# A change to a kernel

A Trainium2 kernel in raw Bass. Each change is traced through the code before it is run; then its result is given, and at the end why.

## The inputs

From the reference program:

~~~python
D_MODEL = 2048
BATCH = 1
SEQ = 256
DEPTH = 1
DEC_BATCH = 1
DEC_SEQ = 32
PAST_LEN = 128
CHUNK = 64
HEAD_DIM = 64
H_A = 12
KV_A = 4
H_IDX = 8
D_IDX = 64
TOPK_MAX = 256
H_B = 10
KV_B = 2
WINDOW = 128
B_PREV = WINDOW // CHUNK
H_C = 10
C_PREV = 8
C_REACH = C_PREV * CHUNK
C_MAX_REL = 256
D_MIX = (H_A + H_B + H_C) * HEAD_DIM
D_FF = 5504
N_BUCKETS = 32
T5_MAX_DIST = 1024
EPS = 1e-6
NEG = -1e30
ATTN_SCALE = HEAD_DIM ** -0.5
IDX_SCALE = (H_IDX * D_IDX) ** -0.5
SPLIT_WIDTHS = (H_A * HEAD_DIM, KV_A * HEAD_DIM, KV_A * HEAD_DIM, H_IDX * D_IDX, D_IDX, H_IDX,
                H_B * HEAD_DIM, KV_B * HEAD_DIM, KV_B * HEAD_DIM,
                H_C * HEAD_DIM, H_C * HEAD_DIM, H_C * HEAD_DIM)
D_IN = sum(SPLIT_WIDTHS)
kernel_name = 'hybrid_streaming_encoder_step'
_drawn_inputs = setup_inputs
def setup_inputs(seed: int = 0) -> dict:
    key = jax.random.key(seed)
    ks = jax.random.split(key, 20)
    nrm = lambda k, shape, s: jax.random.normal(k, shape, jnp.float32) * s
    n_b = min(WINDOW, PAST_LEN)
    n_c = min(C_REACH, PAST_LEN)
    return {
        'x_prompt': nrm(ks[0], (BATCH, SEQ, D_MODEL), 1.0),
        'x_sample': nrm(ks[1], (DEC_BATCH, DEC_SEQ, D_MODEL), 1.0),
        'cache_a_k': nrm(ks[2], (DEPTH, DEC_BATCH, PAST_LEN, KV_A, HEAD_DIM), 1.0),
        'cache_a_v': nrm(ks[3], (DEPTH, DEC_BATCH, PAST_LEN, KV_A, HEAD_DIM), 1.0),
        'cache_a_kidx': nrm(ks[4], (DEPTH, DEC_BATCH, PAST_LEN, D_IDX), 1.0),
        'cache_b_k': nrm(ks[5], (DEPTH, DEC_BATCH, n_b, KV_B, HEAD_DIM), 1.0),
        'cache_b_v': nrm(ks[6], (DEPTH, DEC_BATCH, n_b, KV_B, HEAD_DIM), 1.0),
        'cache_c_k': nrm(ks[7], (DEPTH, DEC_BATCH, n_c, H_C, HEAD_DIM), 1.0),
        'cache_c_v': nrm(ks[8], (DEPTH, DEC_BATCH, n_c, H_C, HEAD_DIM), 1.0),
        'w_in': nrm(ks[9], (DEPTH, D_MODEL, D_IN), D_MODEL ** -0.5),
        'w_out': nrm(ks[10], (DEPTH, D_MIX, D_MODEL), D_MIX ** -0.5),
        'qk_norm': 1.0 + nrm(ks[11], (DEPTH, 6, HEAD_DIM), 0.01),
        'sinks': nrm(ks[12], (DEPTH, H_B), 0.5),
        'c_rel_bias': nrm(ks[13], (DEPTH, 2 * C_MAX_REL + 1, H_C), 0.1),
        't5_rel_bias': nrm(ks[14], (N_BUCKETS, H_A + H_B), 0.1),
        'norm_gains': 1.0 + nrm(ks[15], (DEPTH, 3, D_MODEL), 0.01),
        'w_ffn_gate': nrm(ks[16], (DEPTH, 2, D_MODEL, D_FF), D_MODEL ** -0.5),
        'w_ffn_up': nrm(ks[17], (DEPTH, 2, D_MODEL, D_FF), D_MODEL ** -0.5),
        'w_ffn_down': nrm(ks[18], (DEPTH, 2, D_FF, D_MODEL), D_FF ** -0.5),
    }
def setup_inputs(seed=0):
    import zlib
    import numpy as np
    out = dict(_drawn_inputs(seed))
    spreads = {}
    factors = {'qk_norm': 5.254, 'sinks': 8.0, 'c_rel_bias': 7.729, 't5_rel_bias': 4.903}
    for name, (base, spread) in spreads.items():
        noise = np.random.default_rng([zlib.crc32(name.encode()), seed]).standard_normal(out[name].shape)
        drawn = base * np.exp(spread * noise) if base else spread * noise
        out[name] = __import__('jax').numpy.asarray(drawn.astype(out[name].dtype))
    for name, factor in factors.items():
        out[name] = (out[name] * factor).astype(out[name].dtype)
    return out
~~~

## The kernel

This version passes the check below. Parts that the changes do not touch are left out, as marked.

~~~python
from contextlib import ExitStack
import numpy as np
import concourse.bass as bass
from concourse import mybir
ALU = mybir.AluOpType
ACT = mybir.ActivationFunctionType
AX_X = mybir.AxisListType.X
F32 = mybir.dt.float32
F32R = mybir.dt.float32r
P = 128
HD = 64
CHUNK = 64
H_A, KV_A, H_IDX, H_B, KV_B, H_C = 12, 4, 8, 10, 2, 10
# ... lines 14 to 19 left out
VEC = 3 * P
# ... lines 21 to 32 left out
        self.name, self.strips, self.tiles, self.n0, self.ld0 = name, strips, tiles, n0, ld0
        self.more = more
def plan_phases(d_tiles, f_tiles):
    phases, n, ld = [], 0, 0
# ... lines 37 to 49 left out
            add("prep", 11, d_tiles)
# ... lines 51 to 53 left out
    for a, b in zip(phases, phases[1:]):
        a.next = b
    phases[-1].next = None
# ... lines 57 to 72 stand in the diff
    o_qa = 0
# ... lines 74 to 86 left out
    with ctx:
        def sb(name, shape, dt=F32, scope=ctx):
            return scope.enter_context(nc.sbuf_tensor(name, shape, dt))
        def sem(name):
            return ctx.enter_context(nc.semaphore(name))
# ... lines 92 to 102 left out
        ident = sb("ident", [P, P])
# ... lines 104 to 108 left out
        qk_cols = sb("qk_cols", [P, 6])
# ... lines 110 to 120 left out
        KEYS = T_P + PAST + T_S
# ... lines 122 to 128 stand in the diff
        with ExitStack() as scope:
            xrow = sb("xrow", [P, 3, D], F32, scope)
        with ExitStack() as scope:
            g_act = sb("g_act", [P, NT], F32, scope)
            g_sig = sb("g_sig", [P, NT], F32, scope)
# ... lines 134 to 140 stand in the diff
        z_v = sb("z_v", [P, NT])
# ... lines 142 to 145 left out
        key_hi, key_lo = o_hi[:, 5, :], o_lo[:, 5, :]
# ... lines 147 to 163 stand in the diff
        bias_rev = [sb(f"bias_rev{s}", [P, 2, T_P]) for s in range(2)]
# ... lines 165 to 170 left out
        einv = [sb(f"einv{s}", [P, 2]) for s in range(2)]
# ... lines 172 to 187 stand in the diff
        ld_half = [sem("wo_half_strip_loaded0"), sem("wo_half_strip_loaded1")]
# ... lines 189 to 191 left out
        evac = sem("product_read")
        part_used = sem("wo_strip_half_multiplied")
        x_in = [sem(f"x_loaded{c}") for c in range(4)]
# ... lines 195 to 201 stand in the diff
        start_tr = sem("start_transposed")
        start_cp = sem("start_copied")
        vec_out = sem("bias_vectors_stored")
# ... lines 205 to 220 left out
        m_done = sem("misc_bank_written")
        m_free = sem("misc_bank_read")
        sq_rdy = sem("squares_ready")
        rinv_rdy = sem("inverse_norm_ready")
        qk_rdy = sem("key_tile_normalized")
# ... lines 226 to 246 left out
# ... lines 247 to 263 stand in the diff
        block = ctx.enter_context(nc.Block())
        bank_start = psum[2:7]
        TURNED = 1 + DT
        TOK = [slice(P, 2 * P), slice(0, P), slice(T_P, NT)]
# ... lines 268 to 274 stand in the diff
            return (ph.n0 + s) % 2
# ... lines 276 to 287 left out
        def bodies(eng, ph, body, peel_first=False, strips=2):
# ... lines 289 to 308 left out
        misc_no, norm_no, kout_no, vout_no = {}, {}, {}, {}
# ... lines 310 to 316 stand in the diff
                    norm_no[it] = len(norm_no)
# ... lines 318 to 321 left out
        PREP_MISC = range(1 + 1, at)
# ... lines 323 to 331 stand in the diff
            kt, z, g = {"ka0": (kt_a[:, 0, :], z_prep[:, 0, :], 1), "ka1": (kt_a[:, 1, :], z_prep[:, 1, :], 1),
# ... lines 333 to 336 left out
        PAIR_TILE = {"c": 11, "b": 6}
        phase = {p.name: p for p in phases if p.name not in ("up", "down")}
        def set_squares(b, which):
            return b * 3 + (which + 1)
# ... lines 341 to 349 left out
        def run_sums(v):
            if v < 2 or v % 3 == 1 or v > 9:
# ... lines 352 to 358 stand in the diff
# ... lines 359 to 388 left out
        def _(sp):
# ... lines 390 to 423 left out
            for ph in phases:
                if ph.name in ("up", "down"):
                    first = 1 if ph.n0 == 0 else 0
                    if first:
# ... lines 428 to 433 left out
# ... lines 434 to 449 stand in the diff
# ... lines 450 to 465 left out
                else:
# ... lines 467 to 476 left out
                    for half in range(2):
                        for s in range(2):
# ... lines 479 to 483 left out
                            else:
                                wo_a_heads(sp, ph, s, col, ld_wo[s])
# ... lines 486 to 493 stand in the diff
# ... lines 494 to 497 left out
        def _(pe):
# ... lines 499 to 509 left out
            def strip(ph, j, s, rhs, when=None, part=(0, None)):
                n = strip_no(ph, j, s)
                a, b = part[0], part[1] or ph.tiles
                if a == 0 and not (isinstance(n, int) and n < 2):
                    pe.wait_ge(evac, n - 1)
                if a < 8:
                    if a == 0:
                        pe.wait_ge(lo_rdy, n * 2 + 1)
                    mm = products(ph, j, s, rhs, range(a, min(b, 8)), n, 0, ph.tiles - 1, when)
                if b > 8:
                    if a <= 8:
                        pe.wait_ge(lo_rdy, n * 2 + 2)
                    mm = products(ph, j, s, rhs, range(max(a, 8), b), n, 0, ph.tiles - 1, when)
                if b == ph.tiles:
                    mm.then_inc(used, 1)
# ... lines 525 to 559 left out
            def turn_rows(m, tile, sample0):
                misc_begin(m)
                for t in range(2):
                    pe.transpose(misc_bank(m)[:, t * P:(t + 1) * P], tile[:, t * P:(t + 1) * P], ident[:, :])
                pe.transpose(misc_bank(m)[0:T_S, 2 * P:3 * P], tile[:, sample0:sample0 + T_S], ident[:, :]).then_inc(m_done, 1)
            def settled():
                pe.sem_inc(pe_passed, 1)
# ... lines 567 to 610 left out
            def attention(body, turn, piece, sums):
# ... lines 612 to 624 left out
                def pv(u):
                    p, r = divmod(u, 3)
                    if u == 0:
                        pe.wait_ge(m_free, turn + 1)
# ... lines 629 to 631 left out
# ... lines 632 to 638 stand in the diff
# ... lines 639 to 653 left out
            def last_bodies():
# ... lines 655 to 719 left out
                for v in range(14):
                    piece(v)
                    if v == 0:
                        pe.wait_ge(evac, phase["a"].n0)
# ... lines 724 to 731 stand in the diff
# ... lines 732 to 747 left out
            def prep_items(step):
                for it in PREP_ITEMS.get(step, []):
                    if it[0] == "n":
                        head_sum(misc_no[it], norm_no[it])
                    elif it[0] == "v":
# ... lines 753 to 763 stand in the diff
                        misc_begin(misc_no[it])
                        pe.wait_ge(evac, phase["prep"].n0 + 5)
# ... lines 766 to 780 left out
            def start_slot(n):
                last = n - len(bank_start)
                if last == 0:
                    pe.wait_ge(start_cp, 1)
                elif 0 < last < TURNED:
                    pe.wait_ge(hlo_rdy, last)
                return bank_start[n % len(bank_start)]
            def turn_x(k, plain):
# ... lines 789 to 798 left out
                mm.then_inc(start_tr, 1)
            def keep_warm(count):
# ... lines 801 to 827 stand in the diff
            for k in range(AHEAD):
# ... lines 829 to 841 stand in the diff
                return when
            gated = 0
            for ph in phases:
# ... lines 845 to 865 left out
                elif ph.name == "down":
                    last = ph.tiles - 1
                    def gu_when(k, g=gated, last=last):
                        if k == 0:
# ... lines 870 to 901 stand in the diff
# ... lines 902 to 907 left out
                elif ph.name == "cb":
# ... lines 909 to 911 left out
                    def cb_body(i, ph=ph):
# ... lines 913 to 919 stand in the diff
                elif ph.name == "a":
                    last_bodies()
        def v_place(name):
# ... lines 923 to 927 left out
            cols = slice(t * P, (t + 1) * P)
# ... lines 929 to 941 stand in the diff
            def split(at, halves=(0, 1)):
# ... lines 943 to 988 left out
            def set_deviation(m, b, keys, pairs):
# ... lines 990 to 1002 left out
                act.activation(sd[0:T_S, c0:c1], misc_bank(m)[0:T_S, c0:c1], ACT.Sqrt, bias=eps[0:T_S, :]).then_inc(m_free, 1)
            def place_v(m, v, cols):
# ... lines 1005 to 1016 stand in the diff
# ... lines 1017 to 1039 left out
            def prep_items(step):
                for it in PREP_ITEMS.get(step, []):
                    if it[0] == "n":
                        z, done = {"ka0": (0, 6), "ka1": (1, 7), "kb": (8, 10)}[it[1]]
                        squares(z_prep[:, z, :], phase["prep"].n0 + done)
                        deviation(misc_no[it], norm_no[it])
# ... lines 1046 to 1053 stand in the diff
                        act.wait_ge(m_done, misc_no[it] + 1)
                        act.activation(w_tok[:, 0:2, :], misc_bank(misc_no[it])[:, 0:2 * H_IDX].rearrange("p (t c) -> p t c", t=2), ACT.Copy)
                        act.activation(w_tok[0:T_S, 2, :], misc_bank(misc_no[it])[0:T_S, 2 * H_IDX:3 * H_IDX], ACT.Copy).then_inc(m_free, 1)
# ... lines 1057 to 1066 left out
            def attention_pairs(body, turn, splits, tiles, sums):
                U = body * 6
                for j in range(4):
                    if j == 0:
                        act.wait_ge(v_out, body * 32 + VOUT_PREP * 32)
# ... lines 1072 to 1078 stand in the diff
                        copy_t(U, 2 * j - 2)
# ... lines 1080 to 1087 left out
            def last_bodies():
                for v in range(14):
                    j, k = divmod(v, 3)
                    if v == 0:
# ... lines 1092 to 1098 stand in the diff
                    if scored:
# ... lines 1100 to 1139 left out
            for ph in phases:
# ... lines 1141 to 1167 left out
                elif ph.name == "down" or ph.name == "wo":
                    index = 1 if ph.name == "down" else 2
# ... lines 1170 to 1184 stand in the diff
                                split(following(ph, j, s))
# ... lines 1186 to 1199 left out
                            if h_after:
                                act.wait_ge(evac, strip_no(ph, j, s) + 1)
# ... lines 1202 to 1215 stand in the diff
# ... lines 1216 to 1222 left out
                elif ph.name == "cb":
                    for t in range(4):
                        split(following(ph, t // 2, t % 2))
                        prep_items(11 + t)
# ... lines 1227 to 1233 stand in the diff
                        body(i)
# ... lines 1235 to 1242 stand in the diff
# ... lines 1243 to 1285 left out
            def set_inverses(m, b, keys, pairs):
# ... lines 1287 to 1290 left out
                dve.reciprocal(q_scale[0:T_S, c0:c1], sd[0:T_S, NT + c0:NT + c1]).then_inc(scale_rdy, 1)
                if keys:
                    dve.reciprocal(rinv[:, :], sd[:, 0:NT]).then_inc(kinv_rdy, 1)
# ... lines 1294 to 1299 stand in the diff
                    ins.then_inc(qk_rdy, 1)
# ... lines 1301 to 1374 left out
            def last_bodies():
# ... lines 1376 to 1380 left out
                def scales(m, p, body):
                    set_inverses(m, body, False, (p,))
                def whole(j, t):
                    dve.wait_ge(qn_rdy, j * 2 + (9 + t))
                    read(phase["a"].n0 + j * 2 + t, buf(phase["a"], t), z_q[t][:, :]).then_inc(evac, 1)
                for v in range(12):
# ... lines 1387 to 1396 stand in the diff
# ... lines 1397 to 1454 left out
            for tile, value in ((mean_d[:, :], 1.0 / D), (eps[:, :], EPS), (mean_hd[:, :], 0.0),
# ... lines 1456 to 1462 stand in the diff
                ins = dve.tensor_copy(dst, bank_start[turned % len(bank_start)][rows, src_cols])
                if last:
                    ins.then_inc(start_cp, 1)
# ... lines 1466 to 1485 left out
            def first_pair():
# ... lines 1487 to 1498 left out
                dve.wait_ge(evac, 2)
                dve.tensor_tensor(g_act[:, :], sqx[:, :], rstd[:, :], ALU.mult).then_inc(g_scaled, 1)
                dve.tensor_tensor(u_act[:, :], sd_x[:, :], rstd[:, :], ALU.mult).then_inc(rstd_rdy, 1)
# ... lines 1502 to 1515 stand in the diff
# ... lines 1516 to 1545 left out
                elif ph.name in ("down", "wo"):
# ... lines 1547 to 1555 left out
                    def body(j, ph=ph, index=index, factor=factor, h_after=h_after, final=final):
                        for s in range(2):
# ... lines 1558 to 1562 left out
# ... lines 1563 to 1569 stand in the diff
                                dve.scalar_tensor_tensor(dst[:, 0:P], bank_w[buf(ph, s)][:, 0:P], factor, xT[:, d, 0:P], ALU.mult, ALU.add)\
# ... lines 1571 to 1580 stand in the diff
# ... lines 1581 to 1621 left out
                elif ph.name == "cb":
# ... lines 1623 to 1628 left out
                    def body(i, ph=ph):
                        n = i * 4 + ph.n0
                        m = i * MISC_CB + (MISC_CB0 - MISC_CB)
                        def whole(t):
# ... lines 1633 to 1636 left out
                            else:
                                dve.wait_ge(m_done, m + 1)
# ... lines 1639 to 1645 stand in the diff
# ... lines 1646 to 1650 left out
# ... lines 1651 to 1678 stand in the diff
                    pool.wait_ge(s_add, body * 6 + (3 * p - 3))
                    settled()
                pool.dma_start(bias_rev[p][:, :, :], win[kind][at]).then_inc(bias_ld[p], 16)
# ... lines 1682 to 1724 left out
            def store_v(m, v, cols, prompt, sample, first):
                pool.wait_ge(m_free, m + 1)
# ... lines 1727 to 1742 stand in the diff
# ... lines 1743 to 1746 left out
            for step in range(5, 15):
# ... lines 1748 to 1753 left out
                for it in PREP_ITEMS[step]:
# ... lines 1755 to 1761 stand in the diff
                    key_squares(b, b * 4 + (cb.n0 + 1))
# ... lines 1763 to 1794 left out
_INS = ["x_prompt", "x_sample", "cache_a_k", "cache_a_v", "cache_a_kidx", "cache_b_k", "cache_b_v", "cache_c_k", "cache_c_v",
        "w_in", "w_out", "qk_norm", "sinks", "c_rel_bias", "t5_rel_bias", "norm_gains", "w_ffn_gate", "w_ffn_up", "w_ffn_down"]
def kernel(**inputs):
# ... lines 1798 to 1800 left out
    arrays, args = {}, []
    def add_input(name, a):
# ... lines 1803 to 1822 stand in the diff
~~~

## The check

Each version is built for the chip and then run in the instruction-level simulator with its race detector on. The run must end, and the outputs must be finite and agree with the reference within bounds. A version can fail by a data race, a semaphore race, a deadlock, NaN or inf, wrong values, a read of memory that it has not written, or a refusal by the build. The simulator fills memory that was never written with NaN and refuses most reads of bytes that still belong to an earlier tile.

## Change 1, to the kernel above

~~~diff
--- before.py
+++ after.py
@@ -57,16 +57,17 @@
     return phases
 def encoder_step(nc, xp, xs, cak, cav, caki, cbk, cbv, cck, ccv, w_in, w_out, qk_norm, sinks, c_bias, t5_bias,
                  gains, w_gate, w_up, w_down, onehot,
-                 yp, ys, pak, pav, paki, pbk, pbv, pck, pcv, sak, sav, saki, sbk, sbv, sck, scv):
+                 yt, pak, pav, paki, pbk, pbv, pck, pcv, sak, sav, saki, sbk, sbv, sck, scv):
     T_P, D = xp.shape[1:]
     T_S = xs.shape[1]
-    PAST = cak.shape[2]
+    PAST = cav.shape[2]
     D_IN = w_in.shape[2]
     D_FF = w_gate.shape[3]
     NT = T_P + T_S
     DT, FT = D // P, D_FF // P
     assert T_P == 2 * P and T_S == 32 and PAST == P and w_out.shape[1] == 16 * P
-    assert cbk.shape[2] == P and cck.shape[2] == P
+    assert cbv.shape[2] == P and ccv.shape[2] == P
+    C_ROW = c_bias.shape[1]
     K_P, K_S = T_P // 4, (PAST + T_S) // 4
     phases = plan_phases(DT, FT)
     thirds = [p.more["size"] for p in phases if p.name == "up"][:3]
@@ -122,7 +123,6 @@
         kt_a = sb("kt_a", [P, 2, KEYS])
         kt_b = sb("kt_b", [P, KEYS])
         kt_i = sb("kt_i", [P, KEYS])
-        kt_c = sb("kt_c", [P, KEYS])
         kc_cache = sb("kc_cache", [P, 5, P])
         v_a = sb("v_a", [P, 4, 2 * P])
         v_b = sb("v_b", [P, 4, P])
@@ -134,7 +134,6 @@
             u_act = sb("u_act", [P, NT], F32, scope)
             gu = sb("gu", [P, NT], F32, scope)
             y_t = [sb(f"y_t{s}", [P, NT], F32, scope) for s in range(2)]
-            y_rows = sb("y_rows", [P, 2, 3, P], F32, scope)
         z_prep = sb("z_prep", [P, 10, NT])
         z_q = [sb(f"z_q{s}", [P, NT]) for s in range(2)]
         z_k = sb("z_k", [P, NT])
@@ -147,17 +146,12 @@
         sd = sb("sd", [P, NT + 12])
         rinv = sb("rinv", [P, NT])
         v_c = sb("v_c", [P, 4, P])
-        k_rows = sb("k_rows", [P, 3, P])
+        kt_c = sb("kt_c", [P, KEYS])
+        vec_t5 = sb("vec_t5", [H_A + H_B, VEC])
         with ExitStack() as scope:
-            flip = sb("flip", [P, P], F32, scope)
             gain_rows = sb("gain_rows", [3 * DT, P], F32, scope)
-            qk_rows = sb("qk_rows", [6, P], F32, scope)
             t5_rows = sb("t5_rows", [T5_BUCKETS, H_A + H_B], F32, scope)
             hot = sb("hot", [T5_BUCKETS, VEC], F32, scope)
-            c_rows = sb("c_rows", [P, 3, H_C], F32, scope)
-            cache_rows = sb("cache_rows", [P, 9, P], F32, scope)
-            vec_t5 = sb("vec_t5", [H_A + H_B, VEC], F32, scope)
-            vec_c = sb("vec_c", [H_C, VEC], F32, scope)
         s_buf = [sb(f"s_buf{s}", [P, 2, T_P]) for s in range(2)]
         s_buf += [z_prep[:, 0:2, 0:T_P], z_prep[:, 2:4, 0:T_P]]
         p_t = [sb(f"p_t{r}", [P, 4, P]) for r in range(3)]
@@ -172,16 +166,13 @@
         q_scale = sb("q_scale", [P, 12])
         w_tok = sb("w_tok", [P, 3, H_IDX])
         top8 = sb("top8", [P, 8])
-        CACHE_TILES = [(cache_rows[:, 0, :], kt_a[:, 0, T_P:T_P + PAST]), (cache_rows[:, 1, :], kt_a[:, 1, T_P:T_P + PAST]),
-                       (cache_rows[:, 2, :], kt_i[:, T_P:T_P + PAST]), (cache_rows[:, 3, :], kt_b[:, T_P:T_P + PAST])]
-        CACHE_TILES += [(cache_rows[:, 4 + i, :], kc_cache[:, i, :]) for i in range(5)]
         psum = [ctx.enter_context(nc.psum_tensor(f"bank{b}", [P, 512], F32)) for b in range(8)]
         bank_w = psum[0:2]
         bank_s = psum[2:4]
         bank_t = psum[4:6]
         bank_o = psum[6]
         bank_m = psum[7]
-        vec_dram = nc.dram_tensor("bias_vectors", (H_A + H_B + H_C, VEC), F32, kind="Internal").ap()
+        vec_dram = nc.dram_tensor("bias_vectors", (H_A + H_B, VEC), F32, kind="Internal").ap()
         ld = [sem("strip_loaded0"), sem("strip_loaded1")]
         ld_pool = [sem("wo_a_heads_loaded0"), sem("wo_a_heads_loaded1")]
         ld_wo = [sem("wo_strip_loaded0"), sem("wo_strip_loaded1")]
@@ -195,7 +186,7 @@
         xs_in = sem("x_sample_loaded")
         gains_in = sem("gains_loaded")
         small_in = sem("small_inputs_loaded")
-        cache_in = sem("cache_rows_loaded")
+        cache_in = sem("key_caches_loaded")
         vcache_in = sem("v_cache_loaded")
         pool_built = sem("pool_constants_cleared")
         consts = sem("constants_built")
@@ -247,17 +238,14 @@
         kc_rdy = sem("c_key_cache_placed")
         vc_ld = sem("c_value_cache_loaded")
         v_out = sem("v_rows_stored")
-        k_out = sem("k_rows_stored")
+        k_out = sem("keys_stored")
         misc_out = sem("cache_tails_stored")
         iq_done = sem("index_products_done")
         irelu = sem("index_relu_done")
         iacc = sem("index_scores_summed")
         mask_rdy = sem("selection_ready")
-        y_tr = sem("y_transposed")
-        y_cp = sem("y_copied")
         y_out = [sem("y_stored0"), sem("y_stored1")]
         y_half = sem("last_y_first_rows_ready")
-        ys_cp = sem("last_y_copied_by_vector")
         pe_passed = sem("narrow_product_begins")
         pool_passed = sem("pool_passed_wait")
         dve_link = sem("vector_step")
@@ -268,7 +256,7 @@
         ROWS = [P, P, T_S]
         NKEY = [T_P, P, PAST + T_S]
         KEY0 = [0, 0, T_P]
-        CONSTS = 3
+        CONSTS = 2
         def strip_no(ph, j, s):
             return j * 2 + (ph.n0 + s)
         def buf(ph, s):
@@ -310,7 +298,7 @@
         at = 1 + 1
         for step in range(5, 15):
             for it in PREP_ITEMS[step]:
-                if it[0] in "nvkws":
+                if it[0] in "nvws":
                     misc_no[it] = at
                     at += 1
                 if it[0] == "n":
@@ -323,9 +311,9 @@
         def misc_bank(m):
             return bank_o if isinstance(m, int) and m in PREP_MISC and m % 2 == 0 else bank_m
         KEY_NORMS = len(norm_no)
-        MISC_CB, MISC_CB0 = 3, at
+        MISC_CB, MISC_CB0 = 2, at
         MISC_A0 = MISC_CB0 + 4 * MISC_CB
-        MISC_A1 = MISC_A0 + 3
+        MISC_A1 = MISC_A0 + 2
         MISC_END = MISC_A1 + 2 * 2 + 1
         VOUT_PREP, KOUT_PREP = len(vout_no), len(kout_no)
         def norm_source(name):
@@ -352,7 +340,7 @@
                 return None
             p = 1 if v % 3 == 0 else 0
             body = 4 + v // 3 if p else 5 + v // 3
-            return MISC_A0 + 2 + (body - 5) * 2 + p, body, p
+            return MISC_A0 + 1 + (body - 5) * 2 + p, body, p
         def run_tile(body, p):
             return (PAIR_TILE["b"] if p else PAIR_TILE["c"]) + 4 if body == 4 else body - 5 + 3 * p
         def run_strip(x):
@@ -434,16 +422,15 @@
                         load_x(3)
                         load(ph, 0, 1)
                         for c in range(2):
-                            sp.dma_start(qk_rows[:, c * HD:(c + 1) * HD], qk_norm[0]).then_inc(small_in, 16)
+                            sp.dma_start(qk_cols[c * HD:(c + 1) * HD, :], qk_norm).then_inc(small_in, 16)
                         sp.dma_start(t5_rows[:, :], t5_bias).then_inc(small_in, 16)
                         sp.dma_start(hot[:, :], onehot).then_inc(small_in, 16)
-                        sp.dma_start(c_rows[:, :, :], c_bias[0, 0:VEC].rearrange("(b p) h -> p b h", p=P)).then_inc(small_in, 16)
                         sp.dma_start(sink_rows[:, :, :].rearrange("p a b -> p (a b)"), bass.AP(sinks.tensor, 0, [[0, P], [1, H_B]])).then_inc(small_in, 16)
-                        sp.dma_start(cache_rows[:, 0:2, :].rearrange("p t c -> p (t c)"), cak[0, 0].rearrange("t h d -> t (h d)")).then_inc(cache_in, 16)
+                        sp.dma_start(kt_a[:, :, T_P:T_P + PAST], cak.rearrange("(t p) k -> p t k", p=P)).then_inc(cache_in, 16)
                         for c in range(2):
-                            sp.dma_start(cache_rows[:, 2, c * HD:(c + 1) * HD], caki[0, 0]).then_inc(cache_in, 16)
-                        sp.dma_start(cache_rows[:, 3, :], cbk[0, 0].rearrange("t h d -> t (h d)")).then_inc(cache_in, 16)
-                        sp.dma_start(cache_rows[:, 4:9, :].rearrange("p t c -> p (t c)"), cck[0, 0].rearrange("t h d -> t (h d)")).then_inc(cache_in, 16)
+                            sp.dma_start(kt_i[c * HD:(c + 1) * HD, T_P:T_P + PAST], caki).then_inc(cache_in, 16)
+                        sp.dma_start(kt_b[:, T_P:T_P + PAST], cbk).then_inc(cache_in, 16)
+                        sp.dma_start(kc_cache[:, :, :], cck.rearrange("(t p) k -> p t k", p=P)).then_inc(cache_in, 16)
                         sp.dma_start(v_a[:, 2, :], cav[0, 0].rearrange("t h d -> t (h d)")).then_inc(vcache_in, 16)
                         sp.dma_start(v_b[:, 2, :], cbv[0, 0].rearrange("t h d -> t (h d)")).then_inc(vcache_in, 16)
                     with sp.Fori(first, ph.strips // 2) as j:
@@ -486,8 +473,8 @@
                                 wo_tiles(sp, ph, s, col, (H_A, H_A + 5), 6, 8, ld_wo[s])
                     with sp.Fori(3, ph.strips // 2) as j:
                         wo_loads(j)
-            sp.wait_ge(ys_cp, 1)
-            sp.dma_start(yp[0, P:2 * P, (DT - 1) * P:DT * P], y_rows[:, 1, 1, :]).then_inc(y_out[1], 16)
+            sp.wait_ge(evac, phases[-1].n0 + DT)
+            sp.dma_start(yt[(DT - 1) * P:DT * P, P:NT], y_t[1][:, P:NT]).then_inc(y_out[1], 16)
         WO_LOADS, WO_A_LOADS = 7, 4
         WO_EARLY = 3 * WO_LOADS - 1
         def wo_landed(j):
@@ -632,7 +619,6 @@
                 turn_rows(turn, z_v, T_P)
                 sc(0)
                 sc(1)
-                turn_rows(turn + 1, kt_c, T_P + PAST)
                 piece(1)
                 sc(2)
                 sc(3)
@@ -724,8 +710,6 @@
                         turn_rows(MISC_A0, z_v, T_P)
                     for g in run_scored(v):
                         sc(g)
-                    if v == 0:
-                        turn_rows(MISC_A0 + 1, kt_c, T_P + PAST)
                     for g in run_outputs(v):
                         pv(g)
                     for g in run_scored(v - 1):
@@ -753,11 +737,6 @@
                         tile, strips = {"va0": (2, 8), "va1": (3, 9), "vb": (9, 11)}[it[1]]
                         pe.wait_ge(evac, phase["prep"].n0 + strips)
                         turn_rows(misc_no[it], z_prep[:, tile, :], T_P)
-                    elif it[0] == "k":
-                        kt = {"ka0": kt_a[:, 0, :], "ka1": kt_a[:, 1, :], "ki": kt_i, "kb": kt_b}[it[1]]
-                        if it[1] != "ki":
-                            pe.wait_ge(qk_rdy, norm_no[("n", it[1])] + 1)
-                        turn_rows(misc_no[it], kt, T_P + PAST)
                     elif it[0] == "s":
                         set_sums(misc_no[it], set_squares(0, 2), True, (0, 1))
                     elif it[0] == "w":
@@ -801,27 +780,16 @@
                 for _ in range(count):
                     pe.matmul(bank_m[:, :], warm[:, 0:P], warm, start=True, stop=True)
             def turn_others():
-                pe.wait_ge(small_in, 16 * 6)
+                pe.wait_ge(small_in, 16 * 5)
                 b = start_slot(TURNED)
-                pe.transpose(b[:, 0:6], qk_rows[:, :], ident[0:6, 0:6]).then_inc(start_tr, 1)
-                b = start_slot(TURNED + 1)
                 pe.matmul(b[0:H_A + H_B, 0:VEC], t5_rows[:, :], hot[:, :], start=True, stop=True).then_inc(start_tr, 1)
-                b = start_slot(TURNED + 2)
-                for blk in range(3):
-                    c0 = (2 - blk) * P
-                    pe.matmul(b[0:H_C, c0:c0 + P], c_rows[:, blk, :], flip[:, :], start=True, stop=True)
                 pe.wait_ge(cache_in, 16 * 5)
-                pe.transpose(b[:, 3 * P:4 * P], CACHE_TILES[8][0], ident[:, :]).then_inc(start_tr, 1)
-                for half in range(2):
-                    b = start_slot(TURNED + 3 + half)
-                    for i in range(4):
-                        mm = pe.transpose(b[:, i * P:(i + 1) * P], CACHE_TILES[4 * half + i][0], ident[:, :])
-                    mm.then_inc(start_tr, 1)
             pe.wait_ge(warm_rdy, 1)
-            keep_warm(9)
+            keep_warm(8)
             pe.wait_ge(consts, CONSTS)
             pe.wait_ge(gains_in, 16)
             pe.transpose(start_slot(0)[:, 0:3 * DT], gain_rows[:, :], ident[0:3 * DT, 0:3 * DT]).then_inc(start_tr, 1)
+            keep_warm(2)
             AHEAD = 9
             pe.wait_ge(xs_padded, 2)
             pe.wait_ge(xs_in, 16)
@@ -829,13 +797,6 @@
                 turn_x(k, True)
             for i in range(8):
                 pe.matmul(bank_m[:, 0:NT // 4], warm[:, 0:P], warm[:, 0:NT // 4], start=True, stop=True)
-            def turn_y(ph, k, s):
-                pe.wait_ge(evac, k + (ph.n0 + 1))
-                if not (isinstance(k, int) and k < 2):
-                    pe.wait_ge(y_cp, k - 1)
-                for t in range(2):
-                    pe.transpose(bank_t[s][:, t * P:(t + 1) * P], y_t[s][:, t * P:(t + 1) * P], ident[:, :])
-                pe.transpose(bank_t[s][0:T_S, 2 * P:3 * P], y_t[s][:, T_P:NT], ident[:, :]).then_inc(y_tr, 1)
             def h_when(index):
                 def when(k):
                     pe.wait_ge(hlo_rdy, DT * index + k + 1)
@@ -870,32 +831,9 @@
                             pe.wait_ge(gul_rdy, g + last)
                         if k == last:
                             pe.wait_ge(gul_rdy, g + last + 1)
-                    final = ph.next is None
-                    def down_end(ph, j, when):
-                        strip(ph, j, 0, gu_rhs, when)
-                        turn_y(ph, j * 2 - 1, 1)
-                        strip(ph, j, 1, gu_rhs, when, part=(0, 8))
-                        turn_y(ph, j * 2, 0)
-                        strip(ph, j, 1, gu_rhs, when, part=(8, None))
-                        pe.wait_ge(y_half, 1)
-                        pe.wait_ge(y_cp, DT - 2)
-                        pe.transpose(bank_t[1][:, 0:P], y_t[1][:, 0:P], ident[:, :]).then_inc(y_tr, 1)
-                        pe.wait_ge(evac, ph.n0 + DT)
-                        pe.transpose(bank_o[:, P:2 * P], y_t[1][:, P:2 * P], ident[:, :])
-                        pe.transpose(bank_o[0:T_S, 2 * P:3 * P], y_t[1][:, T_P:NT], ident[:, :]).then_inc(y_tr, 1)
-                    def down_body(j, ph=ph, when=gu_when, final=final):
-                        strip(ph, j, 0, gu_rhs, when)
-                        if final and not (isinstance(j, int) and j == 0):
-                            turn_y(ph, j * 2 - 1, 1)
-                        strip(ph, j, 1, gu_rhs, when)
-                        if final:
-                            turn_y(ph, j * 2, 0)
-                    if final:
-                        down_body(0)
-                    with pe.Fori(1 if final else 0, ph.strips // 2 - (1 if final else 0)) as j:
-                        down_body(j)
-                    if final:
-                        down_end(ph, ph.strips // 2 - 1, gu_when)
+                    with pe.Fori(0, ph.strips // 2) as j:
+                        strip(ph, j, 0, gu_rhs, gu_when)
+                        strip(ph, j, 1, gu_rhs, gu_when)
                     gated += ph.tiles
                 elif ph.name == "prep":
                     strip(ph, 0, 0, h_rhs, h_when(1))
@@ -913,7 +851,7 @@
                         m = i * MISC_CB + (MISC_CB0 - MISC_CB)
                         pe.wait_ge(evac, i * 4 + ph.n0)
                         attention(i - 1, m, lambda j: strip(ph, i * 2 + j // 2, j % 2, h_rhs),
-                                  (m + 2, set_squares(i, 2), True, (0, 1)))
+                                  (m + 1, set_squares(i, 2), True, (0, 1)))
                     cb_body(1)
                     with pe.Fori(2, 5) as i:
                         cb_body(i)
@@ -929,13 +867,13 @@
             flat = lambda x: x[0, 0].rearrange("t h d -> t (h d)")[:, cols]
             return v_a, cols, flat(pav), flat(sav), 0
         def k_place(name):
-            flat = lambda x: x[0, 0].rearrange("t h d -> t (h d)")
             if name == "ki":
-                return paki[0, 0], saki[0, 0], 0, HD
+                return kt_i[0:HD, :], paki, saki, 0
             if name == "kb":
-                return flat(pbk), flat(sbk)[P - T_S:P], 1, P
-            cols = slice(int(name[2]) * P, (int(name[2]) + 1) * P)
-            return flat(pak)[:, cols], flat(sak)[:, cols], 0, P
+                return kt_b, pbk, sbk[:, P - T_S:P], P
+            t = int(name[2])
+            rows = slice(t * P, (t + 1) * P)
+            return kt_a[:, t, :], pak[rows, :], sak[rows, :], 0
         @block.scalar
         def _(act):
             act.dma_start(gain_rows[:, :], gains[0].rearrange("g (k p) -> (g k) p", p=P)).then_inc(gains_in, 16)
@@ -1005,12 +943,6 @@
                 act.wait_ge(m_done, m + 1)
                 act.activation(v[:, 0:2, cols], misc_bank(m)[:, 0:2 * P].rearrange("p (t c) -> p t c", t=2), ACT.Copy)
                 act.activation(v[0:T_S, 3, cols], misc_bank(m)[0:T_S, 2 * P:3 * P], ACT.Copy).then_inc(m_free, 1)
-            def place_k(m, kout):
-                act.wait_ge(m_done, m + 1)
-                if not (isinstance(kout, int) and kout == 0):
-                    act.wait_ge(k_out, kout * 32)
-                act.activation(k_rows[:, 0:2, :], misc_bank(m)[:, 0:2 * P].rearrange("p (t c) -> p t c", t=2), ACT.Copy)
-                act.activation(k_rows[0:T_S, 2, :], misc_bank(m)[0:T_S, 2 * P:3 * P], ACT.Copy).then_inc(m_free, 1)
             def exps(U, u, sink, sign=1.0):
                 b, r = u % 2, u % 3
                 m, n, slot = ROWS[r], NKEY[r], s_slot(U, u)
@@ -1046,8 +978,6 @@
                     elif it[0] == "v":
                         v, cols, _, _, _ = v_place(it[1])
                         place_v(misc_no[it], v, cols)
-                    elif it[0] == "k":
-                        place_k(misc_no[it], kout_no[it])
                     elif it[0] == "s":
                         set_deviation(misc_no[it], 0, True, (0, 1))
                     elif it[0] == "w":
@@ -1072,7 +1002,6 @@
                         if not (isinstance(body, int) and body == 0):
                             act.wait_ge(pv_done, U)
                         place_v(turn, v_c, slice(0, P))
-                        place_k(turn + 1, body + KOUT_PREP)
                     else:
                         if j == 3:
                             out_hi(U, 0, tiles[0])
@@ -1092,7 +1021,6 @@
                         act.wait_ge(v_out, 4 * 32 + VOUT_PREP * 32)
                         act.wait_ge(pv_done, RUN0)
                         place_v(MISC_A0, v_c, slice(0, P))
-                        place_k(MISC_A0 + 1, 4 + KOUT_PREP)
                     elif k == 0 and j < 4:
                         split(run_strip(2 * j + 1), (1,))
                     scored = run_scored(v)
@@ -1170,15 +1098,8 @@
                     h_after = ph.name == "wo" or (ph.more["last"] and ph.more["ffn"] == 0)
                     final = ph.next is None
                     def store_y(k, s):
-                        act.wait_ge(y_tr, k + 1)
-                        if not (isinstance(k, int) and k < 2):
-                            act.wait_ge(y_out[s], (k - s) * 16)
-                        act.activation(y_rows[:, s, 0:2, :], bank_t[s][:, 0:2 * P].rearrange("p (t c) -> p t c", t=2), ACT.Copy)
-                        act.activation(y_rows[0:T_S, s, 2, :], bank_t[s][0:T_S, 2 * P:3 * P], ACT.Copy).then_inc(y_cp, 1)
-                        act.wait_ge(y_cp, k + 1)
-                        act.dma_start(yp[0].rearrange("(t p) c -> p t c", p=P)[:, :, bass.ds(k * P, P)], y_rows[:, s, 0:2, :])\
-                           .then_inc(y_out[s], 16)
-                        act.dma_start(ys[0][:, bass.ds(k * P, P)], y_rows[0:T_S, s, 2, :]).then_inc(y_out[s], 16)
+                        act.wait_ge(evac, k + (ph.n0 + 1))
+                        act.dma_start(yt[bass.ds(k * P, P), :], y_t[s][:, :]).then_inc(y_out[s], 16)
                     def body(j, ph=ph, index=index, h_after=h_after, final=final):
                         for s in range(2):
                             if final:
@@ -1202,14 +1123,8 @@
                                 h_tile(index, j * 2 + s)
                     bodies(act, ph, body, peel_first=3 if ph.name == "wo" else final)
                     if final:
-                        cols = slice((DT - 1) * P, DT * P)
-                        act.wait_ge(y_tr, DT)
-                        act.wait_ge(y_out[1], (DT - 2) * 16)
-                        act.activation(y_rows[:, 1, 0, :], bank_t[1][:, 0:P], ACT.Copy).then_inc(y_cp, 1)
-                        act.wait_ge(y_cp, DT)
-                        act.dma_start(yp[0, 0:P, cols], y_rows[:, 1, 0, :]).then_inc(y_out[1], 16)
-                        act.wait_ge(ys_cp, 2)
-                        act.dma_start(ys[0][:, cols], y_rows[0:T_S, 1, 2, :]).then_inc(y_out[1], 16)
+                        act.wait_ge(y_half, 1)
+                        act.dma_start(yt[(DT - 1) * P:DT * P, 0:P], y_t[1][:, 0:P]).then_inc(y_out[1], 16)
                 elif ph.name == "prep":
                     def body(j, ph=ph):
                         split(following(ph, j, 0))
@@ -1227,7 +1142,7 @@
                     def body(i, ph=ph):
                         m = i * MISC_CB + (MISC_CB0 - MISC_CB)
                         attention_pairs(i - 1, m, cb_splits(ph, i), (i + (PAIR_TILE["c"] - 1), i + (PAIR_TILE["b"] - 1)),
-                                        (m + 2, i, True, (0, 1)))
+                                        (m + 1, i, True, (0, 1)))
                     split((ph, 2, 1))
                     body(1)
                     with act.Fori(2, 4) as i:
@@ -1235,8 +1150,8 @@
                     body(4)
                 elif ph.name == "a":
                     last_bodies()
-            act.wait_ge(y_out[0], DT // 2 * 32)
-            act.wait_ge(y_out[1], DT // 2 * 32 + 16)
+            act.wait_ge(y_out[0], DT // 2 * 16)
+            act.wait_ge(y_out[1], DT // 2 * 16 + 16)
         @block.vector
         def _(dve):
             steps = [0]
@@ -1294,6 +1209,7 @@
                     dve.wait_ge(kinv_rdy, b + 1)
                     if not (isinstance(b, int) and b == 0):
                         dve.wait_ge(qk_done, b * 6 - 3)
+                        dve.wait_ge(k_out, b * 32 + KOUT_PREP * 32)
                     z, gain, places = norm_source("kc")
                     for dst, cols, rows in places:
                         ins = dve.scalar_tensor_tensor(dst, z[rows, cols], qk_cols[rows, gain:gain + 1], rinv[rows, cols], ALU.mult, ALU.mult)
@@ -1387,10 +1303,10 @@
                     j, k = divmod(v, 3)
                     g0, g1 = run_scored(v)
                     if k == 0 and j:
-                        scales(MISC_A0 + 2 * j, 0, j + 4)
+                        scales(MISC_A0 + 2 * j - 1, 0, j + 4)
                     smax(*unit(g0))
                     if k == 1 and j:
-                        scales(MISC_A0 + 1 + 2 * j, 1, j + 4)
+                        scales(MISC_A0 + 2 * j, 1, j + 4)
                     smax(*unit(g1))
                     if k < 2 and j:
                         out_lo(j + 3, k, run_tile(j + 3, k))
@@ -1456,7 +1372,7 @@
                                 (mean_hd[0:HD, 0:HD], 1.0 / HD), (mean_hd2[:, :], 0.0), (mean_hd2[0:HD, 0:1], 1.0 / HD),
                                 (mean_hd2[HD:P, 1:2], 1.0 / HD)):
                 link(dve.memset(tile, value))
-            dve.wait_ge(consts, 2)
+            dve.wait_ge(consts, 1)
             dve.memset(mean_hd[HD:P, HD:P], 1.0 / HD).then_inc(consts, 1)
             def start_copy(turned, dst, src_cols, rows=slice(0, P), last=True):
                 dve.wait_ge(start_tr, turned + 1)
@@ -1502,14 +1418,8 @@
                 dve.wait_ge(rstd_rdy, 1)
             def place_others():
                 n = TURNED
-                start_copy(n, qk_cols[:, :], slice(0, 6))
-                start_copy(n + 1, vec_t5[:, :], slice(0, VEC), slice(0, H_A + H_B))
-                start_copy(n + 2, vec_c[:, :], slice(0, VEC), slice(0, H_C), last=False)
-                start_copy(n + 2, kc_cache[:, 4, :], slice(3 * P, 4 * P))
-                for i in range(4):
-                    start_copy(n + 3, CACHE_TILES[i][1], slice(i * P, (i + 1) * P), last=i == 3)
-                start_copy(n + 4, kc_cache[:, 0:4, :].rearrange("p t c -> p (t c)"), slice(0, 4 * P))
-                dve.wait_ge(small_in, 16 * 6)
+                start_copy(n, vec_t5[:, :], slice(0, VEC), slice(0, H_A + H_B))
+                dve.wait_ge(small_in, 16 * 5)
                 link(dve.tensor_scalar(neg_sinks[:, :, :].rearrange("p a b -> p (a b)"), sink_rows[:, :, :].rearrange("p a b -> p (a b)"),
                                        -1.0, None, ALU.mult))
             for ph in phases:
@@ -1563,7 +1473,7 @@
                             dve.wait_ge(evac, n)
                             d = j * 2 + s
                             if final and not (isinstance(d, int) and d < 2):
-                                dve.wait_ge(y_tr, d - 1)
+                                dve.wait_ge(y_out[s], (d - s) * 8)
                             dst = y_t[s][:, :] if final else xT[:, d, :]
                             src = (wo_bank(j, s) if early else None) or bank_w[buf(ph, s)]
                             if final and isinstance(d, int) and d == DT - 1:
@@ -1571,10 +1481,6 @@
                                    .then_inc(y_half, 1)
                                 dve.scalar_tensor_tensor(dst[:, P:NT], bank_w[buf(ph, s)][:, P:NT], factor, xT[:, d, P:NT], ALU.mult, ALU.add)\
                                    .then_inc(evac, 1)
-                                dve.wait_ge(y_tr, DT + 1)
-                                dve.wait_ge(y_out[1], (DT - 2) * 16)
-                                dve.tensor_copy(y_rows[:, 1, 1, :], bank_o[:, P:2 * P]).then_inc(ys_cp, 1)
-                                dve.tensor_copy(y_rows[0:T_S, 1, 2, :], bank_o[0:T_S, 2 * P:3 * P]).then_inc(ys_cp, 1)
                                 continue
                             dve.scalar_tensor_tensor(dst, src[:, 0:NT], factor, xT[:, d, :], ALU.mult, ALU.add)\
                                .then_inc(evac, 1)
@@ -1639,7 +1545,7 @@
                             read(n + t, buf(ph, t % 2), zs[t][:, :]).then_inc(evac, 1)
                         late = {j: (2, j + 1, j + 2) for j in (1, 2, 3)} if isinstance(i, int) and i == 1 else {}
                         attention_pairs(i - 1, cb_splits(ph, i), [lambda t=t: whole(t) for t in range(4)],
-                                        (i + (PAIR_TILE["c"] - 1), i + (PAIR_TILE["b"] - 1)), (m + 2, i, True, (0, 1)), late)
+                                        (i + (PAIR_TILE["c"] - 1), i + (PAIR_TILE["b"] - 1)), (m + 1, i, True, (0, 1)), late)
                     split((ph, 2, 1))
                     body(1)
                     with dve.Fori(2, 4) as i:
@@ -1651,28 +1557,27 @@
         def _(pool):
             pool.memset(ident[:, :], 0.0).then_inc(pool_built, 1)
             pool.wait_ge(pool_built, 1)
-            pool.memset(flip[:, :], 0.0).then_inc(pool_built, 1)
-            pool.wait_ge(pool_built, 2)
             pool.affine_select(out=ident[:, :], in_=ident[:, :], compare_op=ALU.not_equal, fill=1.0, base=0,
                                pattern=[[-1, P]], channel_multiplier=1).then_inc(consts, 1)
             pool.wait_ge(consts, 1)
-            pool.affine_select(out=flip[:, :], in_=flip[:, :], compare_op=ALU.not_equal, fill=1.0, base=1 - P,
-                               pattern=[[1, P]], channel_multiplier=1).then_inc(consts, 1)
-            pool.wait_ge(consts, 2)
             def settled():
                 pool.sem_inc(pool_passed, 1)
             pool.memset(xrow[T_S:2 * T_S, 2, :], 0.0).then_inc(xs_padded, 1)
             pool.memset(xrow[2 * T_S:P, 2, :], 0.0).then_inc(xs_padded, 1)
             pool.wait_ge(hlo_rdy, DT)
-            for src, dst in ((cbk, sbk), (cbv, sbv), (cck, sck), (ccv, scv)):
+            for src, dst in ((cbv, sbv), (ccv, scv)):
                 pool.dma_start(dst[0, 0, 0:P - T_S], src[0, 0, T_S:P]).then_inc(misc_out, 16)
-            pool.wait_ge(start_cp, 1 + 3)
+            for src, dst in ((cbk, sbk), (cck, sck)):
+                pool.dma_start(dst[:, 0:P - T_S], src[:, T_S:P]).then_inc(misc_out, 16)
+            pool.wait_ge(cache_in, 16 * 5)
+            pool.wait_ge(small_in, 16 * 5)
+            pool.wait_ge(start_cp, 2)
             pool.dma_start(vec_dram[0:H_A + H_B, :], vec_t5[:, :]).then_inc(vec_out, 16)
-            pool.dma_start(vec_dram[H_A + H_B:H_A + H_B + H_C, :], vec_c[:, :]).then_inc(vec_out, 16)
-            pool.wait_ge(vec_out, 32)
+            pool.wait_ge(vec_out, 16)
             def windows(first, step, count, apart):
                 return bass.AP(vec_dram.tensor, first * VEC, [[step * VEC, count], [1, P], [apart * VEC, 2], [1, T_P]])
-            win = {"c": windows(H_A + H_B, 2, 5, 1), "b": windows(H_A, 1, 5, 5),
+            c_win = bass.AP(c_bias.tensor, C_ROW - VEC, [[2 * C_ROW, 5], [1, P], [C_ROW, 2], [1, T_P]])
+            win = {"c": c_win, "b": windows(H_A, 1, 5, 5),
                    "a0": windows(0, 1, 3, 3), "a1": windows(6, 1, 3, 3)}
             def load_bias(kind, at, p, body):
                 if not (isinstance(body, int) and body == 0):
@@ -1727,16 +1632,16 @@
                 settled()
                 pool.dma_start(prompt.rearrange("(t p) c -> p t c", p=P), v[:, first:2, cols]).then_inc(v_out, 16)
                 pool.dma_start(sample, v[0:T_S, 3, cols]).then_inc(v_out, 16)
-            def store_k(m, prompt, sample, first, width):
-                pool.wait_ge(m_free, m + 1)
-                settled()
-                pool.dma_start(prompt.rearrange("(t p) c -> p t c", p=P), k_rows[:, first:2, 0:width]).then_inc(k_out, 16)
-                pool.dma_start(sample, k_rows[0:T_S, 2, 0:width]).then_inc(k_out, 16)
+            def store_k(kt, prompt, sample, first):
+                pool.dma_start(prompt, kt[:, first:T_P]).then_inc(k_out, 16)
+                pool.dma_start(sample, kt[:, T_P + PAST:KEYS]).then_inc(k_out, 16)
             flat = lambda x: x[0, 0].rearrange("t h d -> t (h d)")
             def store_c(m, i):
                 cols = bass.ds(i * P, P)
                 store_v(m, v_c, slice(0, P), flat(pcv)[:, cols], flat(scv)[P - T_S:P, cols], 0)
-                store_k(m + 1, flat(pck)[:, cols], flat(sck)[P - T_S:P, cols], 0, P)
+                pool.wait_ge(qk_rdy, i + (KEY_NORMS + 1))
+                settled()
+                store_k(kt_c, pck[cols, :], sck[cols, P - T_S:P], 0)
             prep = next(p for p in phases if p.name == "prep")
             pool.wait_ge(evac, prep.n0 + 1)
             load_bias("c", 0, 0, 0)
@@ -1755,7 +1660,12 @@
                     if it[0] == "v":
                         store_v(misc_no[it], *v_place(it[1]))
                     if it[0] == "k":
-                        store_k(misc_no[it], *k_place(it[1]))
+                        if it[1] == "ki":
+                            pool.wait_ge(evac, prep.n0 + 5)
+                        else:
+                            pool.wait_ge(qk_rdy, norm_no[("n", it[1])] + 1)
+                        settled()
+                        store_k(*k_place(it[1]))
             def attend(body, nxt, at, turn, project):
                 U, b = body * 6, body + 1
                 if project == "cb":
@@ -1803,20 +1713,32 @@
         a = np.ascontiguousarray(a)
         arrays[f"in_{name}"] = a
         args.append(nc.dram_tensor(f"in_{name}", a.shape, mybir.dt.from_np(a.dtype), kind="ExternalInput").ap())
+    shape = {name: tuple(inputs[name].shape) for name in _INS}
+    laid = {name: np.asarray(inputs[name]) for name in _INS}
+    for name in ("cache_a_k", "cache_a_kidx", "cache_b_k", "cache_c_k"):
+        laid[name] = laid[name].reshape(shape[name][2], -1).T
+    laid["qk_norm"] = laid["qk_norm"][0].T
+    laid["c_rel_bias"] = laid["c_rel_bias"][0, ::-1].T
     for name in _INS:
-        add_input(name, inputs[name])
+        add_input(name, laid[name])
     add_input("t5_onehot", t5_onehot())
-    shape = {name: tuple(inputs[name].shape) for name in _INS}
     depth, batch, past = shape["cache_a_k"][:3]
     seq, dec = shape["x_prompt"][1], shape["x_sample"][1]
     window = shape["cache_b_k"][2]
-    outs = [shape["x_prompt"], shape["x_sample"], (depth, batch, seq, KV_A, HD), (depth, batch, seq, KV_A, HD),
-            (depth, batch, seq, HD), (depth, batch, window, KV_B, HD), (depth, batch, window, KV_B, HD),
-            (depth, batch, seq, H_C, HD), (depth, batch, seq, H_C, HD),
-            (depth, batch, dec, KV_A, HD), (depth, batch, dec, KV_A, HD), (depth, batch, dec, HD),
-            shape["cache_b_k"], shape["cache_b_v"], shape["cache_c_k"], shape["cache_c_v"]]
-    for i, s in enumerate(outs):
-        args.append(nc.dram_tensor(f"out_{i}", s, F32, kind="ExternalOutput").ap())
+    width = shape["x_prompt"][2]
+    outs = [(seq, KV_A, HD), (seq, KV_A, HD), (seq, 1, HD), (window, KV_B, HD), (window, KV_B, HD), (seq, H_C, HD), (seq, H_C, HD),
+            (dec, KV_A, HD), (dec, KV_A, HD), (dec, 1, HD), shape["cache_b_k"][2:], shape["cache_b_v"][2:],
+            shape["cache_c_k"][2:], shape["cache_c_v"][2:]]
+    keys = (0, 2, 3, 5, 7, 9, 10, 12)
+    args.append(nc.dram_tensor("out_y", (width, seq + dec), F32, kind="ExternalOutput").ap())
+    for i, (t, h, d) in enumerate(outs):
+        args.append(nc.dram_tensor(f"out_{i}", (h * d, t) if i in keys else (depth, batch, t, h, d), F32, kind="ExternalOutput").ap())
     encoder_step(nc, *args)
     r = run_bass_kernel_spmd(nc, [arrays], core_ids=[0])
-    return tuple(r.results[0][f"out_{i}"] for i in range(len(outs)))
+    done = r.results[0]
+    y = done["out_y"].T
+    result = [np.ascontiguousarray(y[None, :seq]), np.ascontiguousarray(y[None, seq:])]
+    for i, (t, h, d) in enumerate(outs):
+        out = np.ascontiguousarray(done[f"out_{i}"].T) if i in keys else done[f"out_{i}"]
+        result.append(out.reshape((depth, batch, t, d) if h == 1 else (depth, batch, t, h, d)))
+    return tuple(result)
~~~

### Trace

1. Hunks in order.
- Signature: `yt` replaces `yp, ys`. `PAST` comes from `cav`, and `C_ROW` is new.
- SBUF: `kt_c` moves to the old `k_rows` place and `vec_t5` becomes permanent. `y_rows`, `flip`, `qk_rows`, `c_rows`, `cache_rows`, `vec_c` go, and `vec_dram` has 22 rows.
- Semaphores: `y_tr`, `y_cp`, `ys_cp` go, and `CONSTS` is 2.
- Misc turns: "k" loses its number, `MISC_CB` is 2, and the run's numbers drop by one.
- SP: keys, index keys and `qk_norm` load straight into their final tiles.
- PE: key, start and y transposes go, and the final down loop is plain.
- Act: `place_k` goes, and `store_y` is a DMA from `y_t`.
- DVE: waits on `k_out` and `y_out`.
- Pool: `store_k` reads `kt_*`, and `c_win` reads `c_bias`.
- Host: transposed inputs and outputs.

2. Does the move alias live bytes? The scopes for `xrow` and `g_act` close before `z_prep`, so those overlay. Everything from `z_prep` to `v_c` keeps its order, so its offsets within the overlay do not change. `k_rows` (1536 B) becomes `kt_c` (416·4 = 1664 B) plus `vec_t5` (1536 B). Even if `xrow` reached them, `vec_t5` is written after `start_tr` 18, when every x transpose has been issued and completed in order on PE, which ends PE's reads of `xrow`; the Trainium skill states that matmuls start and complete in program order. `kt_c` is written later still. The shrunken scope (`gain_rows`, `t5_rows`, `hot`, about 2.1 KiB) lies under `s_buf`, first written in the attention as far as the printed lines show. `vec_t5` no longer shares bytes with it. Total growth is small against the removals.

3. Start counts. `small_in`: two qk loads, t5, onehot and sinks make 5, and every printed wait is `16 * 5`. `cache_in`: kt_a, two kt_i, kt_b and kc_cache make 5, matching. `consts`: Pool's ident gives 1, DVE waits 1 and adds the second, so 2 = `CONSTS`. `pool_built` gives 1 and is waited at 1 in the printed lines.
`start_slot(17)` uses bank index 17 % 5 = 2, last used by n = 12, and waits `hlo_rdy` 12. DVE copies from the same index. `start_cp` is 1 for gains and 1 for vec_t5, and Pool waits 2. Unprinted waits on `start_cp` cannot be judged.

4. Who orders the direct loads with their readers? PE waits `cache_in` 80 in `turn_others` before any attention. Pool now waits both sums itself. DVE, which multiplies by `qk_cols`, waits `small_in` 80 in `place_others`. Those totals can only be met when all five DMAs have landed, so sharing one semaphore is safe.

5. Bias values. Old: `flip` has a one where p + j = 127, block blk lands at (2−blk)·128, so `vec_c[h, x] = c_bias[383 − x]`. New: the host reverses 513 rows, r[y] = c[512 − y], and the window starts at 513 − 384 = 129, so x reads c[383 − x]. Equal. Head steps are 2·513 for five pairs and 513 within a pair, as `windows(22, 2, 5, 1)` had it. The largest column is 129 + 127 + 255 = 511 < 513. Band b reads rows 12 to 21 of 22.

6. Misc numbering. Four "k" items leave prep, so `at` keeps its parity. cb: i = 1 gives turn CB0 and sums CB0+1; i = 4 gives CB0+6 and CB0+7; `MISC_A0` = CB0+8.
Run: v = 2 gives A0+1, body 5, p 0; v = 3 gives A0+2; v = 9 gives A0+6. DVE's `scales(MISC_A0 + 2 * j - 1, ...)` at j = 1 is A0+1 and the second is A0+2. They match. Each turn still has one `m_done` and one `m_free` in the printed bodies. `MISC_END` is A0+7, as needed.

7. Removed PE waits: `qk_rdy` before the prep key transposes. Does attention still see normalized keys? The old `turn_rows(turn + 1, kt_c)` had no `qk_rdy` wait of its own, so the c scores ahead of it already carried the c wait. A c count on `qk_rdy` follows the three prep norms on the same semaphore, so kt_a and kt_b are covered. The score lines themselves are left out.

8. `kt_c` against its store. Pool's store i waits `qk_rdy` i + KEY_NORMS + 1; i = 0 is 4, the first c norm. DVE for b = 1 waits `k_out` 32 + 4·32 = 160, which is four prep stores and store 0. Store 1 cannot be issued before norm 1, so no later DMA fills the count. At b = 4 the wait is 256. The sample part, columns 384:416, is inside that norm's write and is stored by the same pair. Is there a cycle? Store i−1 needs norm i−1 and the v turn, both before norm i. `settled()` is still called once per key store, so `pool_passed` keeps its counts.

9. "ki" waits `evac` prep.n0+5. The ka0 strip finishes at 6 and "w" also waits 5, so the index strip is the fifth. `kt_i` is not normalized and not rewritten in the printed lines.

10. y. Act's store k waits `evac` n0+k+1. DVE writing d = 2 waits `y_out[0]` 16, d = 3 waits `y_out[1]` 16, d = 14 waits 112, d = 15 waits (15−1)·8 = 112: seven stores of 1 to 13. One store per parity is in flight at each wait.
The last tile: `y_half`, then Act's DMA of columns 0:P; `evac` n0+16, then SP's of P:NT. The final waits are 8·16 = 128 and 7·16 + 32 = 144 = 128 + 16.
Could DVE's new wait starve? Of `evac`, PE's strip n needs only n−1, so `evac` does not hold strips 2 and 3 once tiles 0 and 1 are evacuated. The placement of `store_y` in Act's loop is left out, but nothing printed after the body stores tile 14, so each slot must store the tile before it, giving 0 to 14.
PE's plain loop only loses the `y_cp` and `y_half` waits, which guarded bank_t and bank_o, no longer written there.

11. Host shapes. `pak` is (256, 256), `sak` (256, 32), `paki` (64, 256), `pbk` (128, 128) from columns 128:256, `sck` (640, 128). Key indices 0, 2, 3, 5, 7, 9, 10, 12 match the argument order. Outputs transpose back, and h = 1 drops the head axis. Tails: `sbk` columns 0:96 from 32:128 and new keys at 96:128, disjoint; `misc_out` still gets four DMAs. All DMAs are plain, without cast, between DRAM and SBUF or within DRAM.

12. No fault follows from the printed lines. The riskiest new access is the DMA read of `kt_c` while DVE prepares the next body, closed by `dve.wait_ge(k_out, b * 32 + KOUT_PREP * 32)`; second is `y_t` reuse, closed by `dve.wait_ge(y_out[s], (d - s) * 8)`. The residual risk is an unprinted wait on a shortened count such as `start_cp`. The forecast is a pass.

Verdict before the run: it passes the check (chance of passing: 84 in 100).

### Result

The version passed the check.

## Why change 1 passed

A near version failed with a data race:

~~~text
RaceCondition: Single-core race (core 0)
WRITE(s_buf1) without proper synchronization with prior op READ(vec_t5) that updates bias_vectors_stored to 16, but this WRITE only waited on bias_vectors_stored >= 0. The prior op is SDMA packets on SWDGE queue 0 (qPoolDynamic) engines 0,1,2,3,4,5,6,7,8,9,10 (#4 on engine 0).
Prior Instruction I-9698 :  PL DMACopy wait:S[start_copied]>=2 out=[dt.float32@bias_vectors_set:[[384, 22], [1, 384]]] in=[dt.float32@vec_t5_set:[[384, 22], [1, 384]]] queue=qPoolDynamic mode=Copy oob_is_err=True cce_op=AluOpType.bypass single_packet=False ant_dge_precooked=False  update:S[bias_vectors_stored]+=16
[cut]
~~~

From that version to this one:

~~~diff
--- before.py
+++ after.py
@@ -148,9 +148,9 @@
         v_c = sb("v_c", [P, 4, P])
         kt_c = sb("kt_c", [P, KEYS])
+        vec_t5 = sb("vec_t5", [H_A + H_B, VEC])
         with ExitStack() as scope:
             gain_rows = sb("gain_rows", [3 * DT, P], F32, scope)
             t5_rows = sb("t5_rows", [T5_BUCKETS, H_A + H_B], F32, scope)
             hot = sb("hot", [T5_BUCKETS, VEC], F32, scope)
-            vec_t5 = sb("vec_t5", [H_A + H_B, VEC], F32, scope)
         s_buf = [sb(f"s_buf{s}", [P, 2, T_P]) for s in range(2)]
         s_buf += [z_prep[:, 0:2, 0:T_P], z_prep[:, 2:4, 0:T_P]]
~~~

The easiest break was the stage behind `pool.dma_start(vec_dram[0:H_A + H_B, :], vec_t5[:, :])`. That DMA reads `vec_t5` asynchronously, and the printed wait on its `vec_out`, `pool.wait_ge(vec_out, 16)`, holds Pool alone.

In the near version `vec_t5` closed the start scope. By declaration order, without padding, it lay after 512 + 88 + 1536 = 2136 bytes and reached 3672; `s_buf1`, 2048 bytes long, covers 2048 to 4096 from the same start. The message names this pair: the write to `s_buf1` had waited on `bias_vectors_stored >= 0` only. The rule, from the message, is that an engine's reuse of a DMA's source bytes must be ordered behind that DMA's completion.

This version declares `vec_t5` with `ctx`, beside `kt_c` and before the scope opens, so no later tile takes its bytes and no wait is needed.

The kernel before the change also had `vec_t5` in the scope, but behind `flip`, `qk_rows`, `c_rows` and `cache_rows`, at 7888 to 9424: under `p_t`, not `s_buf`. What ordered the `p_t` writes is left out; likely the bias load, issued after `pool.wait_ge(vec_out, 32)`. Removing those tiles slid it under `s_buf1`.

On a chip. No chip run of this version is shown, and a pass in the simulator leaves that open.

The trace in hindsight. The forecast was right. Step 2 decided it: `vec_t5` "no longer shares bytes" with `s_buf`. Its "no longer" is wrong about the kernel before the change, where `vec_t5` lay under `p_t`, not `s_buf`. It did not weigh the pending DMA read that made this matter, and step 12 ranked `kt_c` and `y_t` first instead.

Step 10 is false in "only loses the `y_cp` and `y_half` waits, which guarded bank_t and bank_o". The removed code also waited `evac`, in `turn_y` and at `ph.n0 + DT`; the `evac` and `y_half` waits guarded reads of `y_t`. The loss is harmless, since PE no longer reads `y_t`.

Step 2's "first written in the attention", the four prep key stores in steps 6 and 8, step 7's c-score wait, step 9's strip order and step 10's place of `store_y` rest on left-out lines. The pass shows for the simulator that no fault came from these lines, unprinted `start_cp` waits included.

To carry over. When tiles are removed from a scope whose bytes are reused, recompute which later tile lands on each remaining tile, and check that its first write is ordered behind any DMA still reading the old tile.
